# A change to a kernel

A Trainium2 kernel in raw Bass. Each change is traced through the code before it is run; then its result is given, and at the end why.

## The inputs

From the reference program:

~~~python
D_MODEL = 1024
BATCH = 1
SEQ = 256
DEPTH = 2
N_MEM = 256
HEAD_DIM = 64
N_MEM_HEADS = 4
MEM_WIDTH = N_MEM_HEADS * HEAD_DIM
CONV_WIDTH = D_MODEL - MEM_WIDTH
CONV_K = 3
N_Q_HEADS = CONV_WIDTH // HEAD_DIM
N_KV_HEADS = 4
GROUP = N_Q_HEADS // N_KV_HEADS
Q_WIDTH = N_Q_HEADS * HEAD_DIM
KV_WIDTH = N_KV_HEADS * HEAD_DIM
A_PROJ = 3 * CONV_WIDTH + MEM_WIDTH
B_PROJ = Q_WIDTH + MEM_WIDTH
WINDOW = 128
BLOCK = 128
REL_BUCKETS = 32
REL_MAX_DIST = 128
D_FF = ((8 * D_MODEL + 3 * 256 - 1) // (3 * 256)) * 256
N_A = DEPTH // 2
N_B = DEPTH - N_A
EPS = 1e-5
N_MIXERS = 2
N_ML_LAYERS = (DEPTH + 1) // 2
N_NSA_LAYERS = DEPTH // 2
RMS_EPS = 1e-6
LN_EPS = 1e-6
NEG_INF = -1e30
ML_INNER = 2 * D_MODEL
ML_HEADS = 4
ML_DH = ML_INNER // ML_HEADS
ML_CONV = 4
ML_QKV_BLK = 4
ML_NBLK = ML_INNER // ML_QKV_BLK
ML_CHUNK = 64
NSA_HEADS = 16
NSA_GROUPS = 4
NSA_HPG = NSA_HEADS // NSA_GROUPS
NSA_DK = 64
NSA_DV = 64
NSA_INNER = NSA_HEADS * NSA_DV
ROPE_DIM = NSA_DK // 4
def setup_inputs(seed=0):
    out = dict(first_inputs(seed))
    for name, value in second_inputs(seed + 1).items():
        if name != "x":
            out[name + "_2"] = value
    return out
def setup_inputs(seed=0):
    import zlib
    import numpy as np
    out = dict(_drawn_inputs(seed))
    spreads = {}
    factors = {'kv_norm': 3.934,
     'b_sinks': 6.75,
     'mem_norm': 7.967,
     'ml_conv_b_2': 3.077,
     'ml_ln_w_2': 5.395,
     'ml_skip_2': 8.0,
     'nsa_norm_2': 8.0,
     'nsa_b_gate_2': 8.0,
     'nsa_cmp_pe_2': 4.659,
     'final_norm_2': 2.957}
    for name, (base, spread) in spreads.items():
        noise = np.random.default_rng([zlib.crc32(name.encode()), seed]).standard_normal(out[name].shape)
        drawn = base * np.exp(spread * noise) if base else spread * noise
        out[name] = __import__('jax').numpy.asarray(drawn.astype(out[name].dtype))
    for name, factor in factors.items():
        out[name] = (out[name] * factor).astype(out[name].dtype)
    return out
~~~

## The kernel

This version passes the check below. Parts that the changes do not touch are left out, as marked.

~~~python
from contextlib import ExitStack
import numpy as np
import concourse.bass as bass
from concourse import mybir
F32 = mybir.dt.float32
F32R = mybir.dt.float32r
ALU = mybir.AluOpType
ACT = mybir.ActivationFunctionType
AX_X = mybir.AxisListType.X
P = 128
T = 256
D = 1024
KC = D // P
HD = 64
# ... lines 15 to 21 left out
ML_HEADS = 4
ML_CH = 16
ML_SCALE = 512 ** -0.5
NCMP = 15
RING = 6
RAW = 3
AHEAD = 4
# ... lines 29 to 38 left out
        self.u, self.n, self.bank, self.free = u, n, bank, free
_units = 0
_chunks = []
def _plan(entries, banks):
    global _units
    out = {}
    for i, e in enumerate(entries):
        if e[0] == "out":
            out[e] = _units
            _units += 1
            continue
        bank = banks[len(out) % len(banks)] if isinstance(banks, list) else banks(e)
        last = [c.n for c in _chunks if c.bank == bank]
        c = Chunk(_units, len(_chunks), bank, last[-1] + 1 if last else 0)
        _chunks.append(c)
        out[e] = c
        _units += 2 if e[0] in ("V", "vs", "vw") else 1
    return out
def _trip(j):
    return [("u", j), ("b", j), ("c", j)]
A_PRE = [("qm", 0), ("qm", 1)] + _trip(0) + [("K", 0, 0), ("K", 0, 1), ("V", 0)]
A_FILL = [_trip(1), [("K", 1, 0), ("K", 1, 1)], _trip(2), [("V", 1)], _trip(3), _trip(4), _trip(5)]
B_PRE = [("K", 0), ("K", 1), ("V", 0), ("q", 0), ("q", 1)]
B_FILL = [[("q", i // 2 + 2)] if i % 2 == 1 else [] for i in range(12)]
N_PRE = [("kc", 0), ("kc", 1), ("vc", 0), ("vc", 1), ("ks", 0), ("ks", 1), ("kw", 0), ("kw", 1), ("vs",), ("vw",),
# ... lines 64 to 68 left out
OUT_ORDER = [("out", k) for k in range(KC)]
# ... lines 70 to 75 left out
PA = _plan(A_PRE + _flat(A_FILL), [1, 3, 7])
PA_OUT = _plan(OUT_ORDER, [])
PF0 = _plan(FFN_ORDER, _ffn_bank)
PB = _plan(B_PRE + _flat(B_FILL), [1, 3, 7])
PB_OUT = _plan(OUT_ORDER, [])
PF1 = _plan(FFN_ORDER, _ffn_bank)
# ... lines 82 to 85 left out
    if kind == "x":
        return 4 + c % 3
    return (3, 7)[c - Z_LATE] if c in Z_EARLY else 5 + c if c < 2 else (5, 3)[c % 2]
# ... lines 89 to 100 stand in the diff
DRAIN = 5
OUT_FROM = {0: 7, 4: 17, 20: 17}
Y_A_SLOTS = [0, 1, 2, 3, 6, 4, 5, 7]
# ... lines 104 to 108 left out
Y_OF_PAIR = [Y_A_SLOTS.index(6), Y_A_SLOTS.index(7)] + [Y_B + i for i in range(8)] + [Y_N + i for i in range(8)]
# ... lines 110 to 120 left out
def build(nc, xT, memT, stream, cols_d, ident_d, causal_d, bias_d, swamask_d, rope_d, perm_d, sel_d, bd_d, wif_d,
          gatew_d, w1_d, w2_d, out):
    with ExitStack() as ctx:
        def sem(name):
            return ctx.enter_context(nc.semaphore(name))
# ... lines 126 to 148 left out
        Rm = own("Rm", [P, T])
        std = own("std", [P, T])
        cols = own("cols", [P, NCOLS])
        ident = own("ident", [P, P])
        ones = own("ones", [P, P])
        causal = own("causal", [P, P])
        rope = own("rope", [P, 2, T])
        perm = own("perm", [P, P])
        sel4 = own("sel4", [4, 4, P])
        w2 = own("w2", [P, 2, HD])
# ... lines 159 to 174 left out
        E = region(16384)
        F = region(12 * 384 * 4)
# ... lines 177 to 180 left out
        gatew = place("gatew", E + 13824, [P, KC, 48])
# ... lines 182 to 197 left out
        biasm = place("biasm", F, [P, 12, 384])
        swamask = place("swamask", Dr + 4096, [P, 384])
# ... lines 200 to 230 left out
        blk = place("blk", F, [P, 2, 16, 4, NCMP])
# ... lines 232 to 240 left out
        h1 = place("h1", E + 11264, [P, 2, 4 * NCMP])
        n_y = place("n_y", E + 11776, [P, T])
        n_e = place("n_e", E + 12800, [P, 2, T])
        kcmp = place("kcmp", E + 14848, [P, 2, NCMP])
        vcmp = place("vcmp", E + 14976, [NCMP, 4, HD])
        ps = ctx.enter_context(nc.psum_tensor("ps", [P, 8, 512], F32))
        def col(name, i=0, n=1, rows=slice(0, P)):
            if name == "final1*ml":
                return gain2[:, i:i + 1]
            a = COLS[name][0] + i
# ... lines 251 to 257 stand in the diff
        proj_taken = sem("proj_taken")
        consts_set = sem("consts_set")
        sq_summed, rt_ready, coef_ready, probs2_ready = (
            sem("sq_summed"), sem("rt_ready"), sem("coef_ready"), sem("probs2_ready"))
        sq_added = sem("sq_added")
        q_cos = sem("q_cos")
        gain2_ready, ms_ready = sem("gain2_ready"), sem("ms_ready")
        x_ready, sq_ready, sumsq_ready, std_ready, rms_ready = (
            sem("x_ready"), sem("sq_ready"), sem("sumsq_ready"), sem("std_ready"), sem("rms_ready"))
        hi_ready, lo_ready = sem("hi_ready"), sem("lo_ready")
        rrow_turned, rcol_ready = sem("rrow_turned"), sem("rcol_ready")
        silu_ready, prod_ready, yhi_ready, y_ready = (
            sem("silu_ready"), sem("prod_ready"), sem("yhi_ready"), sem("y_ready"))
        bias_ready = sem("bias_ready")
        scores_ready, rowmax_ready, exp_ready, probs_ready, turned, pT_copied, pT2_copied, head_out = (
            sem("scores_ready"), sem("rowmax_ready"), sem("exp_ready"), sem("probs_ready"), sem("turned"),
            sem("pT_copied"), sem("pT2_copied"), sem("head_out"))
        conv_ready, xconv_ready, qk_ready, qk_copied, vT_ready, vT_copied, vt_ready, vt_copied = (
            sem("conv_ready"), sem("xconv_ready"), sem("qk_ready"), sem("qk_copied"), sem("vT_ready"),
            sem("vT_copied"), sem("vt_ready"), sem("vt_copied"))
        gsum_ready, g_negabs, g_exp, g_ln, g_ready, g_m, g_em_ready, g_turned, gcol_ready = (
            sem("gsum_ready"), sem("g_negabs"), sem("g_exp"), sem("g_ln"), sem("g_ready"), sem("g_m"),
            sem("g_em_ready"), sem("g_turned"), sem("gcol_ready"))
        mS, mB, m_e, m_w, m_mask, m_em, m_s, m_num, m_den, m_sq, m_var, m_v, m_std, m_done, v_centred = (
            sem(n) for n in ("mS", "mB", "m_e", "m_w", "m_mask", "m_em", "m_s", "m_num", "m_den", "m_sq", "m_var",
                             "m_v", "m_std", "m_done", "v_centred"))
        q_turned, q_roped, gw_ready, cols_landed = (
            sem("q_turned"), sem("q_roped"), sem("gw_ready"), sem("cols_landed"))
        glog_ready, gexp_ready, gates_ready, glog_done = (
            sem("glog_ready"), sem("gexp_ready"), sem("gates_ready"), sem("glog_done"))
        blk_ready, h1_sum, h1_ready, cmp_sum, cmp_ready = (
            sem("blk_ready"), sem("h1_sum"), sem("h1_ready"), sem("cmp_sum"), sem("cmp_ready"))
        acc_done, z_exp, z_den, z_inv, z_silu = (sem(n) for n in ("acc_done", "z_exp", "z_den", "z_inv", "z_silu"))
        dve_chain, act_chain = sem("dve_chain"), sem("act_chain")
        out_stored = sem("out_stored")
        def z_of(c):
            return zlo[:, c, :] if c < 8 else zhi[:, c - 8, :]
        NEEDS = {}
        for c in range(2):
            NEEDS["mem", 0, c] = PA["K", 0, 1].n + 1
# ... lines 298 to 300 left out
        for c in range(8):
            NEEDS["nsa", 0, c] = PN["q", c].n + 1
        class Chain:
            def __init__(self, eng, s):
                self.eng, self.sem, self.n, self.loop = eng, s, 0, 0
            def __call__(self, ins):
                ins.then_inc(self.sem, 1)
                self.n += 1
                self.eng.wait_ge(self.sem, self.n + self.loop)
        block = ctx.enter_context(nc.Block())
        @block.sync
        def _(sp):
            sp.dma_start(raw[:, 0, :], stream[0]).then_inc(landed[0], 16)
            sp.dma_start(cols[:], cols_d).then_inc(cols_landed, 16)
            for p in range(4):
                sp.dma_start(x[:, 2 * p:2 * p + 2, :], xT[:, 2 * p:2 * p + 2, :]).then_inc(x_landed[p], 16)
            for u in range(1, RAW):
                sp.dma_start(raw[:, u % RAW, :], stream[u]).then_inc(landed[u % RAW], 16)
            def load(u, s):
                sp.wait_ge(wl_ready, u - RAW + 1)
                sp.dma_start(raw[:, s % RAW, :], stream[u]).then_inc(landed[s % RAW], 16)
# ... lines 322 to 332 stand in the diff
            for u in range(UNITS // RING * RING, UNITS):
                load(u, u)
            for p in range(4):
                sp.wait_ge(x_ready, 29 + p)
                sp.dma_start(out[:, 2 * p:2 * p + 2, :], x[:, 2 * p:2 * p + 2, :]).then_inc(out_stored, 16)
            sp.wait_ge(out_stored, 64)
        @block.tensor
        def _(pe):
# ... lines 341 to 346 left out
            def project_to(u, s, bank, free, hx, first=None):
                if free is not None:
                    pe.wait_ge(proj_taken, free)
                weights(u)
                for k in range(KC):
                    if first is not None:
# ... lines 353 to 397 left out
            def turn_r(r, norm, bank):
                pe.wait_ge(rms_ready, norm + 1)
                for st in range(2):
                    mm = pe.transpose(ps[:, bank, st:st + 1], r[0:1, st * P:st * P + P], ident[0:1, 0:1])
                mm.then_inc(rrow_turned, 1)
            def attend(a, b, plan, fills, hx, out_plan, y0, slots):
                done = 0
                for i in range(a, b + DRAIN):
                    if i < b:
                        scores(i)
                    kind, c = kind_at(fills, i - a - 1)
                    if plan is PN and kind == "q":
                        rope_turn(4 + c, 7, T)
                    if a <= i - 3 < b:
                        turn(i - 3)
                    if a <= i - 4 < b:
# ... lines 414 to 419 stand in the diff
                for k in range(done, KC):
                    out_unit(k, out_plan, y0, slots, b, plan)
            def out_unit(k, out_plan, y0, slots, b, plan):
                if k == 0:
                    pe.wait_ge(exp_ready, b)
                    pe.wait_ge(proj_taken, max(c.n for c in plan.values()) + 1)
                pe.wait_ge(y_ready, y0 + k + 1)
                accumulate(out_plan["out", k], out_plan["out", k], slots[k], k == 0, k == KC - 1)
            def fill(i, plan, fills, hx):
                for e in fills[i]:
                    kind, c = kind_at(fills, i - 1)
                    if plan is PN and kind == "q":
                        pe.wait_ge(rt_ready, c - 1)
                    if e[0] == "V":
                        project_tokens(plan[e], hxm)
                    else:
                        project(plan[e], hxm if e[0] == "K" else hx)
            def scores(t):
                kind, layer, i = TASKS[t]
                c, par = i // 2, i % 2
                rows = slice(HD * par, HD * par + HD)
# ... lines 441 to 450 left out
                elif kind == "swa":
                    for st in range(2):
                        mm = pe.matmul(sa[:, st * P:st * P + P + st * P], qm[rows, c, st * P:st * P + P],
# ... lines 454 to 459 stand in the diff
                        o = slice(st * P, st * P + P + st * P)
                        pe.matmul(sa[:, o], nqr[rows, c, tok], ks[rows, kc, 0:P + st * P], start=True, stop=True)
                        pe.matmul(sb[:, o], nqr[rows, c, tok], kw[rows, kc, 0:P + st * P], start=True, stop=True)
                        mm = pe.matmul(sa[:, 384 + NCMP * st:384 + NCMP * st + NCMP], nq[rows, c, tok],
                                       kcmp[rows, kc, :], start=True, stop=True)
                mm.then_inc(scores_ready, 1)
            def turn(t):
# ... lines 467 to 472 stand in the diff
                        pe.wait_ge(pT2_copied, t - NSA[0])
                elif t >= 2:
                    pe.wait_ge(pT_copied, t - 1)
                pr = prob[:, t % 3, :]
                if kind == "mem":
                    for st in range(2):
                        for mt in range(2):
                            mm = pe.transpose(ps[:, 4 + t % 2, mt * T + st * P:mt * T + st * P + P],
                                              pr[:, st * T + mt * P:st * T + mt * P + P], ident[:])
                else:
                    for b in range(2 if kind == "nsa" else 1):
                        for k in range(3):
                            mm = pe.transpose(ps[:, 4 + (b if kind == "nsa" else t % 2), k * P:k * P + P],
                                              pr[:, b * 416 + k * P:b * 416 + k * P + P], ident[:])
                    if kind == "nsa":
                        for st in range(2):
                            mm = pe.transpose(ps[0:NCMP, 4 + st, 384:512],
                                              pr[:, 384 + NCMP * st:384 + NCMP * st + NCMP], ident[:])
                mm.then_inc(turned, 1)
            def head(t):
# ... lines 493 to 496 left out
                if par == 0 and kind == "nsa" and c >= 1:
# ... lines 498 to 500 left out
                rows = slice(HD * par, HD * par + HD)
# ... lines 502 to 504 left out
                if kind == "mem":
                    if layer == 0:
                        pe.wait_ge(proj_taken, PA["V", 0].n + 1)
                    h = i
                    for mt in range(2):
                        mm = pe.matmul(o, mv[:, layer, mt, h * HD:h * HD + HD], pt[:, mt * T:mt * T + T],
                                       start=(mt == 0), stop=(mt == 1))
                elif kind == "swa":
                    g = 2 * (c // 3) + par
                    pe.matmul(o, vb[:, 0, g * HD:g * HD + HD], pt[:, 0:T], start=True, stop=False)
                    mm = pe.matmul(o1, vb[:, 1, g * HD:g * HD + HD], pt[:, T:T + P], start=False, stop=True)
                else:
                    pe.wait_ge(pT2_copied, t - NSA[0] + 1)
                    g = 2 * (c // 4) + par
                    gc = slice(g * HD, g * HD + HD)
# ... lines 520 to 523 left out
                    cmp_p = pt[0:NCMP, :].rearrange("p (s c) -> p s c", s=2)[:, :, 384:512]
                    mm = pe.matmul(o, vcmp[:, g, :], cmp_p, start=False, stop=True)
                mm.then_inc(head_out, 1)
            def ffn(plan, norm, y0, hs):
                u0, n0 = plan["g", 0].u, plan["g", 0].n
                project(plan["g", 0], hxa, 8 * hs)
                project(plan["up", 0], hxa)
                sumsq(0, norm)
                project(plan["g", 1], hxa)
                project(plan["up", 1], hxa)
# ... lines 534 to 547 left out
            for j, e in enumerate(A_PRE):
                if e[0] == "V":
                    project_tokens(PA[e], hxm)
                elif e[0] == "K":
# ... lines 552 to 565 stand in the diff
            sumsq(0, 3)
            project_tokens(PB["V", 0], hxb)
            turn_r(R, 3, 4)
            project(PB["q", 0], hxa, 32)
            project(PB["q", 1], hxa)
            attend(SWA[0], MEM_B[1], PB, B_FILL, hxa, PB_OUT, Y_B, range(KC))
# ... lines 572 to 583 left out
            def gate_sums(c):
# ... lines 585 to 594 left out
                for st in range(2):
                    mm = pe.transpose(ps[:, 7, st * P:st * P + P], vTc[:, c % 2, st * P:st * P + P], ident[:])
                mm.then_inc(vt_ready, 1)
            for c in range(ML_CH + 2):
                if c < ML_CH:
                    project(PM["x", c], hxa, 48 if c == 0 else None)
                else:
                    project(PM["z", c - ML_CH], hxa)
                if c == 1:
                    sumsq(0, 5)
                if c == 2:
                    sumsq(1, 6)
                    for z in Z_EARLY:
                        project(PM["z", z], hxa)
# ... lines 609 to 613 left out
                if c == 3:
                    pe.wait_ge(proj_taken, PM["z", Z_EARLY[1]].n + 1)
# ... lines 616 to 618 left out
            def ml_scores(h):
                if h >= 2:
                    pe.wait_ge(m_s, h - 1)
                for c in range(4):
                    pe.matmul(ps[:, h % 2, 0:T], mkk[:, 4 * h + c, 0:P], mq[:, 4 * h + c, :], start=(c == 0),
                              stop=(c == 3))
                for c in range(4):
                    mm = pe.matmul(ps[:, h % 2, T:T + P], mkk[:, 4 * h + c, P:T], mq[:, 4 * h + c, P:T],
                                   start=(c == 0), stop=(c == 3))
                mm.then_inc(mS, 1)
            def ml_rows(h):
                if h >= 1:
                    pe.wait_ge(m_em, h)
# ... lines 632 to 637 stand in the diff
            mm.then_inc(g_turned, 1)
            pe.wait_ge(vt_copied, ML_CH)
            pe.wait_ge(g_em_ready, 1)
# ... lines 641 to 662 left out
            def gate_chunks(a, b):
                for c in range(a, b):
                    project(PM["z", c], hxa)
            def ml_out(a, b):
                for c in range(a, b):
                    pe.wait_ge(y_ready, Y_ML + c + 1)
                    u = PM_OUT["out", c]
# ... lines 670 to 677 stand in the diff
                gate_chunks(*Z_BEHIND[h])
                if h == ML_HEADS - 1:
                    pe.wait_ge(proj_taken, PM["z", Z_LATE - 1].n + 1)
# ... lines 681 to 683 left out
            def rope_turn(r, bank, at):
                e = (("ks", 0), ("ks", 1), ("kw", 0), ("kw", 1))[r] if r < 4 else ("q", r - 4)
                pe.wait_ge(proj_taken, PN[e].n + 1)
                if 2 <= r < 6:
                    pe.wait_ge(q_roped, r - 1)
                src = (ks[:, 0, :], ks[:, 1, :], kw[:, 0, :], kw[:, 1, :])[r] if r < 4 else nq[:, r - 4, :]
                pe.matmul(ps[:, bank, at:at + T], perm[:], src, start=True, stop=True).then_inc(q_turned, 1)
            def compress(kv, t0, t1):
                if t0 == 0:
                    pe.wait_ge(blk_ready, kv + 1)
                for t in range(t0, t1):
                    mm = pe.matmul(ps[:, 1 + kv, 0:4 * NCMP], w1[:, kv, t, :],
# ... lines 696 to 698 left out
            def compress_out(kv):
                pe.wait_ge(h1_ready, kv + 1)
                if kv == 1:
                    pe.wait_ge(cmp_ready, 1)
                for g in range(4):
                    h1g = h1[:, kv, g * NCMP:g * NCMP + NCMP]
                    if kv == 0:
                        rows = slice(HD * (g % 2), HD * (g % 2) + HD)
                        mm = pe.matmul(ps[rows, 4, g // 2 * NCMP:g // 2 * NCMP + NCMP], w2[:, 0, :], h1g,
                                       start=True, stop=True)
                    else:
                        mm = pe.matmul(ps[0:NCMP, 4, HD + g * HD:2 * HD + g * HD], h1g, w2[:, 1, :],
                                       start=True, stop=True)
                mm.then_inc(cmp_sum, 1)
            for j, e in enumerate(N_PRE):
                if e[0] in ("vs", "vw"):
                    project_tokens(PN[e], hxa)
                else:
                    project(PN[e], hxa, 56 if j == 0 else None)
# ... lines 718 to 728 left out
                if j == 9:
                    pe.wait_ge(gw_ready, 1)
                    pe.wait_ge(proj_taken, PN["vs",].n + 1)
# ... lines 732 to 738 left out
                    mm.then_inc(glog_done, 1)
                if j == 11:
                    rope_turn(4, 0, 0)
# ... lines 742 to 749 stand in the diff
        @block.scalar
        def _(act):
            link = Chain(act, act_chain)
            def split(v):
                if v >= RING:
                    act.wait_ge(unit_done, v - RING + 1)
                act.wait_ge(landed[v % RAW], 16 * (v // RAW + 1))
                act.activation(wh[:, v % RING, :], raw[:, v % RAW, :], ACT.Copy).then_inc(wh_ready, 1)
            def ahead(u):
                if u + AHEAD < UNITS:
                    split(u + AHEAD)
            def ahead_in_loop(i, s):
                v = s + AHEAD
# ... lines 763 to 769 left out
            def split_and_square(src, hx, gain, rnd=None, landed=None):
                for p in range(4):
                    if landed is not None:
                        act.wait_ge(landed[p], 16)
                    if rnd is not None:
                        act.wait_ge(x_ready, 4 * rnd + p + 1)
                    if hx is not None:
                        for k in (2 * p, 2 * p + 1):
                            act.activation(hx[:, k, 0, :], src[:, k, :], ACT.Copy, scale=col(gain, k))\
                                .then_inc(hi_ready, 1)
                    act.activation(xsq[:, 2 * p:2 * p + 2, :], src[:, 2 * p:2 * p + 2, :], ACT.Square)\
                        .then_inc(sq_ready, 1)
            def highs(src, hx, gain):
                for k in range(KC):
                    act.activation(hx[:, k, 0, :], src[:, k, :], ACT.Copy, scale=col(gain, k)).then_inc(hi_ready, 1)
# ... lines 785 to 788 left out
            def attend(a, b, plan, fills, out_plan):
                done = 0
                for i in range(a, b + DRAIN):
                    if a <= i - 4 < b:
                        copy_turned(i - 4)
                    if i - DRAIN >= a and (i - DRAIN) % 2 == 1:
                        head_high(i - DRAIN)
                    if a <= i - 2 < b and TASKS[a][0] == "nsa":
                        normalise_window(i - 2)
                    if a <= i - 1 < b:
                        exps(i - 1)
                    for e in (fills[i - a - 1] if 1 <= i - a <= len(fills) else []):
                        if e[0] == "c":
                            high(t_y[:], e[1], e[1])
                        if e[0] == "z":
                            act.wait_ge(proj_taken, plan[e].n + 1)
                            act.activation(n_e[:, e[1] % 2, :], zs[:, e[1], :], ACT.Exp, scale=-1.0)\
                                .then_inc(z_exp, 1)
                    for e in (fills[i - a] if i - a < len(fills) else []):
                        ahead_of(plan[e], e)
                    if i - a >= OUT_FROM[a]:
                        ahead(out_plan["out", done])
                        done += 1
                for k in range(done, KC):
                    ahead(out_plan["out", k])
# ... lines 814 to 839 left out
            def normalise_window(t):
                act.wait_ge(coef_ready, t - NSA[0] + 1)
# ... lines 842 to 845 left out
            def copy_turned(t):
# ... lines 847 to 851 left out
                if kind == "nsa":
                    act.activation(pT[0:NCMP, t % 2, 384:512], ps[0:NCMP, 4, 384:512], ACT.Copy)
                bank = 4 if kind == "nsa" else 4 + t % 2
                act.activation(pT[:, t % 2, 0:n], ps[:, bank, 0:n], ACT.Copy).then_inc(pT_copied, 1)
                if kind == "nsa":
                    act.activation(pT[0:NCMP, t % 2, 896:1024], ps[0:NCMP, 5, 384:512], ACT.Copy)
                    act.activation(pT[:, t % 2, 512:896], ps[:, 5, 0:384], ACT.Copy).then_inc(pT2_copied, 1)
            def head_high(t):
                kind, layer, i = TASKS[t]
                c = i // 2 + (6 if kind == "mem" else 0)
                if kind == "nsa":
# ... lines 863 to 870 left out
            def high(src, slot, m):
                act.wait_ge(prod_ready, m + 1)
                act.activation(y[:, slot, 0, :], src, ACT.Copy).then_inc(yhi_ready, 1)
            def ffn(plan, norm, m0, rnd, gain):
                u0, n0 = plan["g", 0].u, plan["g", 0].n
# ... lines 876 to 893 left out
                        ahead_in_loop(i, s0 + 3 * j + 2)
                ahead(u0 + 3 * FC - 1)
# ... lines 896 to 905 stand in the diff
                if j == 1:
                    split_and_square(mem, hxm, "mem_norm")
# ... lines 908 to 911 left out
            attend(*MEM_A, PA, A_FILL, PA_OUT)
# ... lines 913 to 920 left out
            attend(SWA[0], MEM_B[1], PB, B_FILL, PB_OUT)
# ... lines 922 to 929 left out
            for c in range(ML_CH + 2):
                if c < ML_CH:
                    ahead(PM["x", c].u)
                    if c == 2:
                        for z in Z_EARLY:
                            ahead(PM["z", z].u)
# ... lines 936 to 939 left out
                elif c < ML_CH + 2:
                    ahead(PM["z", c - ML_CH].u)
# ... lines 942 to 965 left out
            def gate_silu(c):
                act.wait_ge(proj_taken, PM["z", Z_LATE - 1].n + 1)
                if c >= 2:
                    act.wait_ge(prod_ready, M_ML + c - 1)
                act.activation(z_s[:, c % 2, :], z_of(c), ACT.Silu).then_inc(silu_ready, 1)
# ... lines 971 to 998 left out
            for j, e in enumerate(N_PRE):
# ... lines 1000 to 1002 left out
                if j in (8, 11):
                    kv = int(j == 11)
                    act.wait_ge(h1_sum, kv + 1)
                    act.activation(h1[:, kv, :], ps[:, 1 + kv, 0:4 * NCMP], ACT.Silu).then_inc(h1_ready, 1)
# ... lines 1007 to 1013 left out
        def _(dve):
            link = Chain(dve, dve_chain)
            def low(s, wait):
                dve.wait_ge(wh_ready, wait)
                dve.tensor_tensor(wl[:, s % RING, :], raw[:, s % RAW, :], wh[:, s % RING, :].bitcast(F32),
                                  ALU.subtract).then_inc(wl_ready, 1)
# ... lines 1020 to 1030 left out
            def invert(norm, dst):
                dve.wait_ge(std_ready, norm + 1)
                dve.reciprocal(dst[:], std[:]).then_inc(rms_ready, 1)
                dve.wait_ge(rms_ready, norm + 1)
            def take_from(u, bank, dst, r, scale=None):
                dve.wait_ge(unit_done, u + 1)
                src = ps[:, bank, 0:T]
                if scale is None:
                    dve.tensor_tensor(dst, src, r[:], ALU.mult).then_inc(proj_taken, 1)
                else:
                    dve.scalar_tensor_tensor(out=dst, in0=src, scalar=scale, in1=r[:], op0=ALU.mult,
# ... lines 1042 to 1046 left out
            def take(c, dst, r, scale=None):
                take_from(c.u, c.bank, dst, r, scale)
            def take_tokens(c, dst):
                dve.wait_ge(unit_done, c.u + 2)
                for st in range(2):
                    mm = dve.tensor_scalar(dst[:, st, :], ps[:, c.bank, st * T:st * T + T], rcol[:, st:st + 1],
# ... lines 1053 to 1057 left out
            def residual(rnd, u_last, after=None):
                for p in range(4):
# ... lines 1060 to 1065 left out
                    if after is not None and p:
                        after(p - 1)
                if after is not None:
                    after(3)
                ahead(u_last)
            def low_part(src, slot, yi):
                dve.wait_ge(yhi_ready, yi + 1)
                dve.tensor_tensor(y[:, slot, 1, :], src, y[:, slot, 0, :].bitcast(F32), ALU.subtract)\
                    .then_inc(y_ready, 1)
            def attend(a, b, plan, fills, take_fill, out_plan):
                nsa = TASKS[a][0] == "nsa"
                taken = 0
                for i in range(a, b + DRAIN):
                    done = i - DRAIN if i - DRAIN >= a and (i - DRAIN) % 2 == 1 else None
                    if done is not None and nsa:
                        gate_pair(done)
                    t = i if i < b else None
                    u = i - 2 if a <= i - 2 < b else None
                    if nsa:
                        maxima_and_probs(None, u)
                        u = None
                    if done is not None:
                        head_low(done)
                    kind, c = kind_at(fills, i - a - 2)
                    if nsa and kind == "z":
                        dve.wait_ge(z_den, c + 1)
                        dve.reciprocal(n_e[:, c % 2, :], n_e[:, c % 2, :]).then_inc(z_inv, 1)
                    last = fills[i - a - 1] if 1 <= i - a <= len(fills) else []
                    for e in last:
                        take_fill(e)
                    maxima_and_probs(t, u)
                    kind, c = kind_at(fills, i - a - 1)
                    if nsa and kind == "q":
# ... lines 1099 to 1104 stand in the diff
                        ahead(out_plan["out", taken])
                        taken += 1
                for k in range(taken, KC - 1):
                    ahead(out_plan["out", k])
            def maxima_and_probs(t, u):
# ... lines 1110 to 1116 left out
                kt = TASKS[t][0] if t is not None else None
                ku, _, iu = TASKS[u] if u is not None else (None, 0, 0)
# ... lines 1119 to 1122 left out
                if ku:
                    v = u % 3
                    n = 6 if ku == "nsa" else 2
# ... lines 1126 to 1128 left out
                elif kt == "swa":
                    ht = swa_head(TASKS[t][2])
                    sa = ps[:, 2 * b, 0:384]
                    mark("biased", dve.tensor_tensor(sa, sa, biasm[:, ht, :], ALU.add))
                elif kt == "nsa":
                    both = ps[:, 2 * b:2 * b + 2, :]
                    diag = both.rearrange("p a (i c) -> p a i c", c=T)[:, :, :, 0:P]
                    dve.tensor_tensor(diag, diag, causal[:].unsqueeze(1).unsqueeze(1).to_broadcast([P, 2, 2, P]),
                                      ALU.add)
                    cm = ps[:, 2 * b, 384:384 + 2 * NCMP]
                    mark("biased", dve.tensor_tensor(cm, cm, col("cmpmask", 0, 2 * NCMP), ALU.add))
# ... lines 1140 to 1149 left out
                elif kt == "nsa":
# ... lines 1151 to 1159 left out
                elif ku == "nsa":
# ... lines 1161 to 1169 left out
                if ku == "nsa":
                    dve.wait_ge(coef_ready, u - NSA[0] + 1)
# ... lines 1172 to 1187 left out
            def head_low(t):
                kind, layer, i = TASKS[t]
                c = i // 2 + (6 if kind == "mem" else 0)
                low_part(n_y[:] if kind == "nsa" else ps[:, 6, 0:T], c, Y_OF_PAIR[t // 2])
            def ffn(plan, norm, si0, y0, rnd, u_last, gain, stage):
                residual(rnd, u_last, lambda p: lows(x, hxa, gain, stage, (2 * p, 2 * p + 1)))
                u0 = plan["g", 0].u
# ... lines 1195 to 1206 left out
                up(u0 + 1, plan["up", 0].n, 0, si0, y0)
# ... lines 1208 to 1210 left out
                up(u0 + 3, plan["up", 1].n, 1, si0 + 1, y0 + 1)
                ahead(u0 + 4)
                shift, s0 = divmod(u0 + 5, RING)
                n0 = plan["g", 0].n
# ... lines 1215 to 1226 left out
            dve.memset(cu[:, 0:2], 0.0)
            dve.memset(eps[:, 2:3], 1.0).then_inc(consts_set, 1)
            dve.wait_ge(cols_landed, 16)
# ... lines 1230 to 1238 stand in the diff
                    take_tokens(c, mv[:, e[1], :, :])
                elif e[0] == "K":
                    take(c, mk[:, e[1], e[2], :], Rm)
                elif e[0] == "qm":
                    take(c, qm[:, e[1], :], R, scale=SCALE)
                else:
                    take(c, {"u": t_u, "b": t_b, "c": t_c}[e[0]][:], R)
# ... lines 1246 to 1256 left out
                low_part(t_y[:], j, Y_A_SLOTS.index(j))
            for j, e in enumerate(A_PRE):
                if e == ("K", 0, 0):
                    ahead(PA[e].u)
                    invert(1, Rm)
                    take_from(PA[e].u, PA[e].bank, mk[:, 0, 0, :], Rm)
                    continue
                ahead_of(PA[e], e)
                if e == ("V", 0):
                    take_rcol(0, 4)
# ... lines 1267 to 1276 stand in the diff
            ahead(PB["K", 0].u)
            ahead(PB["K", 1].u)
            invert(3, R)
# ... lines 1280 to 1285 left out
            for c in range(2):
                ahead(PB["q", c].u)
                take(PB["q", c], qm[:, c, :], R, scale=SCALE)
            def take_b(e):
                take(PB[e], qm[:, e[1], :], R, scale=SCALE)
            attend(SWA[0], MEM_B[1], PB, B_FILL, take_b, PB_OUT)
# ... lines 1292 to 1309 left out
            for c in range(ML_CH + 3):
                if c < ML_CH:
                    xp = xpad[:, c % 2, :]
                    ch = PM["x", c]
                    ahead(ch.u)
                    if c == 0:
# ... lines 1316 to 1319 left out
                        invert(6, Rm)
                        link(dve.tensor_tensor(Rm[:], Rm[:], R[:], ALU.mult))
                    if c >= 2:
                        dve.wait_ge(vT_ready, c - 1)
                    take_from(ch.u, ch.bank, xp[:, 3:T + 3], Rm)
# ... lines 1325 to 1335 left out
                    if c == 2:
                        for z in Z_EARLY:
                            ahead(PM["z", z].u)
                            take(PM["z", z], z_of(z), Rm)
# ... lines 1340 to 1350 left out
                if ML_CH <= c < ML_CH + 2:
                    ahead(PM["z", c - ML_CH].u)
            dve.wait_ge(gsum_ready, 1)
            dve.tensor_scalar(g_i[:], ps[0:4, 3, 0:T], col("bif", rows=slice(0, 4)), None, ALU.add)
            link(dve.tensor_scalar(g_f[:], ps[32:36, 3, 0:T], col("bif", rows=slice(32, 36)), None, ALU.add))
            link(dve.tensor_scalar(g_n[:], g_f[:], -1.0, None, ALU.mult))
# ... lines 1357 to 1362 stand in the diff
            link(dve.memset(g_f[:], 1.0))
            link(dve.tensor_tensor_scan(g_F[:], g_f[:], g_n[:], 0.0, ALU.mult, ALU.add))
# ... lines 1365 to 1383 left out
            def gate_chunks(a, b):
                for c in range(a, b):
                    ahead(PM["z", c].u)
                    take(PM["z", c], z_of(c), Rm)
            def gated(a, b):
                for c in range(a, b):
# ... lines 1390 to 1396 left out
                            .then_inc(prod_ready, 1)
                    if c >= 1:
# ... lines 1399 to 1406 stand in the diff
                if h + 1 < ML_HEADS:
                    decays(h + 1)
                gate_chunks(*Z_BEFORE[h])
                if h == ML_HEADS - 1:
                    gated(0, 3)
                if h + 1 < ML_HEADS:
# ... lines 1413 to 1421 left out
                gate_chunks(*Z_BEHIND[h])
                if h == ML_HEADS - 1:
# ... lines 1424 to 1430 left out
                if h == ML_HEADS - 1:
# ... lines 1432 to 1438 left out
                if h == ML_HEADS - 1:
# ... lines 1440 to 1446 left out
            residual(4, PM_OUT["out", ML_CH - 1], lambda p: lows(x, hxa, "nsa", 7, (2 * p, 2 * p + 1)))
            def rotate(r, bank, at):
                src = (ks[:, 0, :], ks[:, 1, :], kw[:, 0, :], kw[:, 1, :])[r] if r < 4 else nq[:, r - 4, :]
                dst = src if r < 4 else nqr[:, r - 4, :]
                dve.wait_ge(q_turned, r + 1)
                dve.tensor_tensor(rt[:], ps[:, bank, at:at + T], rope[:, 1, :], ALU.mult)
                link(dve.tensor_tensor(dst, src, rope[:, 0, :], ALU.mult))
                dve.tensor_tensor(dst, dst, rt[:], ALU.add).then_inc(q_roped, 1)
                dve.wait_ge(q_roped, r + 1)
            def blocks(kv, kc):
                view = kraw[:, kc, :].rearrange("p (b a q) -> p a b q", a=8, q=2)
                for par in range(2):
                    rows = slice(HD * par, HD * par + HD)
                    pos = col("pe", 32 * kv, 32, rows).rearrange("p (a q) -> p a q", q=2)
                    for q in range(2):
                        for th in range(2):
                            e = dve.tensor_tensor(
                                blk[HD * q:HD * q + HD, kv, 8 * th:8 * th + 8, 2 * kc + par, :],
                                view[rows, :, th:th + NCMP, q],
                                pos[:, 8 * th:8 * th + 8, q].unsqueeze(2).to_broadcast([HD, 8, NCMP]), ALU.add)
                return e
            for j, e in enumerate(N_PRE):
                c = PN[e]
# ... lines 1470 to 1479 left out
                elif e[0] == "q":
                    take(c, nq[:, e[1], :], R, scale=SCALE)
                elif j:
                    take(c, {"kc": kraw, "vc": kraw, "ks": ks, "kw": kw}[e[0]][:, e[1], :], R)
# ... lines 1484 to 1503 left out
            link(e)
            rotate(4, 0, 0)
# ... lines 1506 to 1513 stand in the diff
                else:
                    take(PN[e], zs[:, e[1], :], R)
            attend(*NSA, PN, N_FILL, take_n, PN_OUT)
# ... lines 1517 to 1520 left out
        def _(pool):
            def sum_squares(n):
                for p in range(1, 4):
                    pool.wait_ge(sq_ready, 4 * n + p + 1)
                    q = xsq2 if n == 6 else xsq
                    if p > 1:
                        pool.wait_ge(sq_added, 2 * n + p - 1)
                    e = nc.gpsimd.tensor_tensor(q[:, 0:2, :], q[:, 0:2, :], q[:, 2 * p:2 * p + 2, :], ALU.add)
# ... lines 1529 to 1538 stand in the diff
            pool.dma_start(bdv[:], bd_d[:, 2]).then_inc(bd_landed, 16)
            sum_squares(6)
            pool.wait_ge(sumsq_ready, 7)
            pool.dma_start(wif[:], wif_d).then_inc(wif_landed, 16)
            for h in range(ML_HEADS):
# ... lines 1544 to 1549 left out
            sum_squares(7)
            for i in range(len(N_FILL) + 1):
# ... lines 1552 to 1556 left out
                if kind == "q":
                    pool.wait_ge(proj_taken, PN[e].n + 1)
                    nc.gpsimd.tensor_tensor(nqr[:, e[1], :], nq[:, e[1], :], rope[:, 0, :], ALU.mult)\
# ... lines 1560 to 1567 left out
def stream_units(a):
# ... lines 1569 to 1586 left out
    def head_cols(heads):
        return np.concatenate([np.arange(h * HD, h * HD + HD) for h in heads])
    w = a["a_w_in"][0]
    for e in A_PRE + _flat(A_FILL):
# ... lines 1591 to 1629 left out
def lay_out(a):
# ... lines 1631 to 1673 left out
    rope = np.zeros((P, 2, T), f)
    rope[:, 0] = 1
    perm = np.zeros((P, P), f)
# ... lines 1677 to 1694 left out
    gatew = np.asarray(a["nsa_w_in_2"])[0][:, 3584:3632].reshape(KC, P, 48).transpose(1, 0, 2)
    w1 = np.asarray(a["nsa_cmp_w1_2"])[0].reshape(2, 16, P, P).transpose(2, 0, 1, 3)
    w2 = np.asarray(a["nsa_cmp_w2_2"])[0].transpose(1, 0, 2)
# ... lines 1698 to 1717 left out
~~~

## The check

Each version is built for the chip and then run in the instruction-level simulator with its race detector on. The run must end, and the outputs must be finite and agree with the reference within bounds. A version can fail by a data race, a semaphore race, a deadlock, NaN or inf, wrong values, a read of memory that it has not written, or a refusal by the build. The simulator fills memory that was never written with NaN and refuses most reads of bytes that still belong to an earlier tile.

## Change 1, to the kernel above

~~~diff
--- before.py
+++ after.py
@@ -89,12 +89,12 @@
 PM = _plan([("x", c) for c in range(3)] + [("z", c) for c in Z_EARLY] + [("x", c) for c in range(3, ML_CH)]
            + [("z", c) for c in range(Z_LATE)], _ml_bank)
 PM_OUT = _plan([("out", c) for c in range(ML_CH)], [])
-PN = _plan(N_PRE, [5, 6, 7])
+PN = _plan(N_PRE, lambda e: 2 if e == N_PRE[3] else 5 + (N_PRE.index(e) - (N_PRE.index(e) > 3)) % 3)
 PN.update(_plan(_flat(N_FILL), [7]))
 PN_OUT = _plan(OUT_ORDER, [])
 UNITS = _units
-Z_BEFORE = [(2, 4), (5, 7), (8, 10), (11, 14)]
-Z_BEHIND = [(4, 5), (7, 8), (10, 11), (14, 14)]
+Z_BEFORE = [(2, 4), (5, 7), (8, 11), (12, 14)]
+Z_BEHIND = [(4, 5), (7, 8), (11, 12), (14, 14)]
 TASKS = ([("mem", 0, i) for i in range(4)] + [("swa", 0, i) for i in range(12)]
          + [("mem", 1, i) for i in range(4)] + [("nsa", 0, i) for i in range(16)])
 MEM_A, SWA, MEM_B, NSA = (0, 4), (4, 16), (16, 20), (20, 36)
@@ -251,7 +251,7 @@
             return cols[rows, a:a + n]
         landed = [sem(f"landed{i}") for i in range(RAW)]
         x_landed = [sem(f"x_landed{i}") for i in range(4)]
-        mem_landed, consts_landed = sem("mem_landed"), sem("consts_landed")
+        mem_landed, ident_landed, consts_landed = sem("mem_landed"), sem("ident_landed"), sem("consts_landed")
         bias_landed, bd_landed, wif_landed, w1_landed = (
             sem("bias_landed"), sem("bd_landed"), sem("wif_landed"), sem("w1_landed"))
         wh_ready, wl_ready, unit_done = sem("wh_ready"), sem("wl_ready"), sem("unit_done")
@@ -322,11 +322,7 @@
             sp.dma_start(mem[:], memT).then_inc(mem_landed, 16)
             for u in range(RAW, RING):
                 load(u, u)
-            for dst, src in ((ident[:], ident_d), (causal[:], causal_d), (rope[:], rope_d), (perm[:], perm_d),
-                             (sel4[:], sel_d), (w2[:], w2_d), (gatew[:], gatew_d)):
-                sp.dma_start(dst, src).then_inc(consts_landed, 16)
-            sp.dma_start(biasm[:], bias_d).then_inc(bias_landed, 16)
-            sp.dma_start(swamask[:], swamask_d).then_inc(bias_landed, 16)
+            sp.dma_start(ident[:], ident_d).then_inc(ident_landed, 16)
             with sp.Fori(1, UNITS // RING) as i:
                 for s in range(RING):
                     load(RING * i + s, s)
@@ -414,6 +410,8 @@
                         head(i - 4)
                     if i - a < len(fills):
                         fill(i - a, plan, fills, hx)
+                    if plan is PN and i - a == 1:
+                        compress_out(1)
                     if i - a >= OUT_FROM[a]:
                         out_unit(done, out_plan, y0, slots, b, plan)
                         done += 1
@@ -454,6 +452,8 @@
                                        kb[rows, c // 3, 0:P + st * P], start=True, stop=True)
                 else:
                     pe.wait_ge(q_roped, 5 + c)
+                    if t == NSA[0] + 1:
+                        pe.wait_ge(h1_ready, 2)
                     kc = c // 4
                     for st in range(2):
                         tok = slice(st * P, st * P + P)
@@ -467,6 +467,7 @@
                 kind, layer, i = TASKS[t]
                 pe.wait_ge(probs_ready, t + 1)
                 if kind == "nsa":
+                    pe.wait_ge(cmp_ready, 2)
                     pe.wait_ge(probs2_ready, t - NSA[0] + 1)
                     pe.wait_ge(pT_copied, t)
                     if t > NSA[0]:
@@ -552,14 +553,15 @@
                     project(PA[e], hxm, 8 if e == ("K", 0, 0) else None)
                 else:
                     project(PA[e], hxa, 0 if j == 0 else None)
-                if j == 1:
+                if j == 0:
                     sumsq(0, 0)
                 if e == ("K", 0, 0):
                     sumsq(2, 1)
                 if e[0] == "V":
-                    pe.wait_ge(consts_landed, 16 * 7)
+                    pe.wait_ge(ident_landed, 16)
                     turn_r(Rm, 1, 4)
             attend(*MEM_A, PA, A_FILL, hxa, PA_OUT, 0, Y_A_SLOTS)
+            pe.wait_ge(consts_landed, 16 * 6)
             ffn(PF0, 2, Y_FFN0, 2)
             project(PB["K", 0], hxb, 24)
             project(PB["K", 1], hxb)
@@ -632,6 +634,7 @@
                 pe.matmul(ps[:, 2, 0:T], sel4[:, h, :], g_M[:], start=True, stop=True)
                 pe.matmul(ps[:, 2, T:2 * T], sel4[:, h, :], g_em[:], start=True, stop=True).then_inc(mB, 1)
             ml_scores(0)
+            ml_scores(1)
             pe.wait_ge(g_ready, 1)
             for st in range(2):
                 mm = pe.transpose(ps[:, 3, T + 4 * st:T + 4 * st + 4], g_g[0:4, st * P:st * P + P], ident[0:4, 0:4])
@@ -670,8 +673,9 @@
                     accumulate(u, u, c % 4, c == 0, c == ML_CH - 1)
             ml_rows(0)
             for h in range(ML_HEADS):
+                if 0 < h < ML_HEADS - 1:
+                    ml_scores(h + 1)
                 if h + 1 < ML_HEADS:
-                    ml_scores(h + 1)
                     ml_rows(h + 1)
                 gate_chunks(*Z_BEFORE[h])
                 ml_values(h)
@@ -742,8 +746,7 @@
                     pe.wait_ge(glog_ready, 1)
                     compress_out(0)
             rope_turn(5, 3, 0)
-            compress_out(1)
-            pe.wait_ge(cmp_ready, 2)
+            pe.wait_ge(cmp_ready, 1)
             pe.wait_ge(q_roped, 6)
             attend(*NSA, PN, N_FILL, hxa, PN_OUT, Y_N, range(KC))
             sumsq(0, 8)
@@ -896,10 +899,11 @@
             split(0)
             act.wait_ge(cols_landed, 16)
             split_and_square(x, hxa, "mix0", landed=x_landed)
-            for v in range(1, AHEAD):
-                split(v)
+            split(1)
+            split(2)
             act.wait_ge(consts_set, 2)
             root(0, 0)
+            split(3)
             act.wait_ge(mem_landed, 16)
             for j, e in enumerate(A_PRE):
                 ahead_of(PA[e], e)
@@ -1099,6 +1103,10 @@
                         dve.wait_ge(q_turned, 5 + c)
                         dve.wait_ge(q_roped, 4 + c)
                         dve.tensor_tensor(rt[:], ps[:, 7, T:2 * T], rope[:, 1, :], ALU.mult).then_inc(rt_ready, 1)
+                    if nsa and i - a == 1:
+                        dve.wait_ge(cmp_sum, 2)
+                        dve.tensor_copy(vcmp[:].rearrange("p g d -> p (g d)"), ps[0:NCMP, 4, HD:5 * HD])\
+                            .then_inc(cmp_ready, 1)
                     for e in (fills[i - a] if i - a < len(fills) else []):
                         ahead_of(plan[e], e)
                     if i - a >= OUT_FROM[a]:
@@ -1230,9 +1238,10 @@
             low(0, 1)
             lows(x, hxa, "mix0", 0)
             dve.tensor_tensor(gain2[:], col("final1", 0, KC), col("ml", 0, KC), ALU.mult).then_inc(gain2_ready, 1)
-            for v in range(1, AHEAD):
-                low(v, v + 1)
+            low(1, 2)
+            low(2, 3)
             invert(0, R)
+            low(3, 4)
             def take_a(e):
                 c = PA[e]
                 if e[0] == "V":
@@ -1267,10 +1276,10 @@
                 take_a(e)
                 if j == 1:
                     lows(mem, hxm, "mem_norm", 1)
-            dve.wait_ge(consts_landed, 16 * 7)
+            attend(*MEM_A, PA, A_FILL, take_a, PA_OUT)
+            dve.wait_ge(consts_landed, 16 * 6)
             link(dve.tensor_copy(gwh[:], gatew[:]))
             dve.tensor_tensor(gwl[:], gatew[:], gwh[:].bitcast(F32), ALU.subtract).then_inc(gw_ready, 1)
-            attend(*MEM_A, PA, A_FILL, take_a, PA_OUT)
             ffn(PF0, 2, S_FFN0, Y_FFN0, 0, PA_OUT["out", 7], "ffn0", 2)
             residual(1, PF0["out", FC - 1], lambda p: lows(x, hxb, "kv", 3, (2 * p, 2 * p + 1)))
             dve.wait_ge(bias_ready, 1)
@@ -1357,6 +1366,8 @@
             dve.tensor_tensor(g_n[:], g_n[:], g_f[:], ALU.min).then_inc(g_negabs, 1)
             dve.wait_ge(vt_copied, ML_CH)
             centre(ML_HEADS - 1)
+            for c in range(2):
+                take(PM["z", c], z_of(c), Rm)
             dve.wait_ge(g_ln, 1)
             link(dve.tensor_scalar(g_n[:], g_f[:], 0.0, None, ALU.min))
             link(dve.tensor_tensor(g_n[:], g_n[:], g_e[:], ALU.subtract))
@@ -1399,8 +1410,6 @@
                         low_part(z_y[:, (c - 1) % 2, :], (c - 1) % 4, Y_ML + c - 1)
                         if c < ML_CH:
                             ahead(PM_OUT["out", c - 1])
-            for c in range(2):
-                take(PM["z", c], z_of(c), Rm)
             decays(0)
             weigh(0)
             for h in range(ML_HEADS):
@@ -1506,8 +1515,6 @@
             dve.wait_ge(cmp_sum, 1)
             dve.tensor_copy(kcmp[:].rearrange("p k c -> p (k c)"), ps[:, 4, 0:2 * NCMP]).then_inc(cmp_ready, 1)
             rotate(5, 3, 0)
-            dve.wait_ge(cmp_sum, 2)
-            dve.tensor_copy(vcmp[:].rearrange("p g d -> p (g d)"), ps[0:NCMP, 4, HD:5 * HD]).then_inc(cmp_ready, 1)
             def take_n(e):
                 if e[0] == "q":
                     take(PN[e], nq[:, e[1], :], R, scale=SCALE)
@@ -1529,10 +1536,16 @@
                     e.then_inc(sq_added if p < 3 else sq_summed, 1)
             sum_squares(0)
             sum_squares(1)
+            for dst, src in ((causal[:], causal_d), (rope[:], rope_d), (perm[:], perm_d), (sel4[:], sel_d),
+                             (w2[:], w2_d), (gatew[:], gatew_d)):
+                pool.dma_start(dst, src).then_inc(consts_landed, 16)
+            sum_squares(2)
+            pool.dma_start(biasm[:], bias_d).then_inc(bias_landed, 16)
+            pool.dma_start(swamask[:], swamask_d).then_inc(bias_landed, 16)
             pool.wait_ge(bias_landed, 32)
             nc.gpsimd.tensor_tensor(biasm[:], biasm[:], swamask[:].unsqueeze(1).to_broadcast([P, 12, 384]),
                                     ALU.add).then_inc(bias_ready, 1)
-            for n in range(2, 6):
+            for n in range(3, 6):
                 sum_squares(n)
             pool.wait_ge(x_ready, 16)
             pool.dma_start(bdqk[:], bd_d[:, 0:2]).then_inc(bd_landed, 16)
~~~

### Trace

1. Hunks in order.
   - PN plan: `("vc",1)` goes to bank 2, the other N_PRE entries go to 5 + reduced index % 3, and Z_BEFORE/Z_BEHIND move z10 and z11.
   - New semaphore `ident_landed`. SP keeps only the ident load.
   - PE `attend`: `compress_out(1)` at i-a==1 (bank 4). `scores` for NSA task 1 waits `h1_ready` 2, and `turn` waits `cmp_ready` 2.
   - PE start: `sumsq(0, 0)` moves to j==0, `ident_landed` 16 is waited before `turn_r`, and `consts_landed` 96 before the FFN.
   - PE ML: `ml_scores(1)` is hoisted, and the loop issues heads 2 and 3. The wait before NSA attend becomes `cmp_ready` 1.
   - ACT and DVE start: the third split and low move behind root and invert.
   - DVE: vcmp copy inside attend, gatew copy after MEM_A attend, z0/z1 takes earlier.
   - Pool: six constant DMAs after `sum_squares(1)`, bias DMAs after `sum_squares(2)`.

2. Plan arithmetic. `_plan` calls `banks(e)` for a non-list, so the lambda is legal. Indices 0..11 get 5,6,7,2,5,6,7,5,6,7,5,6, taking q0 and q1 as entries 10 and 11. `free` is computed from `_chunks` per bank, so it follows the new banks. The first fill in bank 7 waits for vw's take. Unit and chunk numbers do not move, since the entry order is unchanged.

3. Can PE write bank 2 at j=3 while ML data is still read there? Its `free` gives no cover. `project(PN[e], hxa, 56 if j == 0 else None)` gates on the highs and lows of the new x. The lows come from the callback of `residual(4, ...)`, the last batch after all four residual steps, behind all DVE work on ML. The body of the gate is left out, but the argument shows its base. Bank 2's next user is `compress(1, ...)`, behind `blk_ready` 2, and its blocks read kraw, filled by the vc takes. That orders the take before the overwrite.

4. Does the bank shift disturb the gate-logit matmul at j==9? That point waits for the vs take, and vs moves from bank 7 to 6 while vw moves from 5 to 7. If the logits sat in bank 7 they would now hit vw. However `compress_out(0)` writes bank 4 behind `pe.wait_ge(glog_ready, 1)`, which fits logits in bank 4, and the vs take scales by `rcol`, whose transposed row uses bank 4 elsewhere (`turn_r(R, 3, 4)`). The wait then protects bank 4 whatever bank vs has. The matmul line is left out, so this stays an inference.

5. Banks entering NSA attend. PE waits `q_roped` 6, so q0 (bank 5), q1 (bank 6) and the rope results in banks 0 and 3 have been read. Task 0 scores use banks 0 and 1. Bank 1's compression sum was read before `h1_ready` 1, which `compress_out(0)` waited for. Task 1 uses banks 2 and 3, and bank 2 may still be read by ACT's second Silu. The added `pe.wait_ge(h1_ready, 2)` orders that.

6. Bank 4 in attend. `compress_out(1)` waits `h1_ready` 2 and `cmp_ready` 1, so the kcmp columns are already copied. The matmul's start clears bits only. DVE then waits `cmp_sum` 2 and copies 15 × 256 values. The first `turn`, at i-a=3, waits `cmp_ready` 2 before overwriting bank 4. The first read of vcmp is in `head` at i-a=4, later on PE. vcmp starts at E+14976. n_e ends at 14848 and kcmp at 14968, so they stay apart.

7. Does the moved copy create a cycle at i-a=1?
   - PE order: scores(21), the rope turn of the preceding q if there is one, fill(1), compress_out(1).
   - fill(1) may wait for bank 7's previous take and, for q2, `rt_ready` 1.
   - DVE issues `take_fill` and the `rt` multiply before `dve.wait_ge(cmp_sum, 2)`.
   - fill(1)'s weights were split four units ahead, before this point.
   - ACT's second Silu was issued in N_PRE.

   No edge returns from compress_out(1) to a later DVE instruction. At i-a=2 and at the last trip the added clause is absent.

8. Start. PE projects unit 0, then sums squares with `sq_summed` from Pool. ACT needs that sum in `root(0, 0)` after splits 0, 1, 2, and PE reaches it with unit 0 only. DVE does low 1, low 2, invert, low(3, 4). ACT performs split(3) after root, which does not need DVE's invert. SP's load of unit 3 needs `wl_ready` 1, from low(0). Is `ones` set by then? `consts_set` precedes `low(0, 1)` on DVE, and PE's unit 0 needs that low. The chain has no loop.

9. Constants. Only ident is needed by PE through MEM_A, and `pe.wait_ge(ident_landed, 16)` precedes the transposes. There are six DMAs on `consts_landed`, and both waits are 16 * 6, the full total, so no partial completion can satisfy them. PE's waits cover sel4, perm and w2. DVE's cover causal, rope and gatew. Pool's own late rope read follows `proj_taken` of PN chunks, hence after DVE's wait.

10. Overlays. gatew occupies E+13824..15360 and now must survive until after MEM_A. FFN work follows DVE's gatew copy, because its hxa lows come later on DVE. A-phase tenants of E are left out. biasm stood in F from the start before, so loading it later narrows its life. swamask at Dr+4096 now lives during FFN0, and its DMA follows `sq_ready` 12, which follows residual 0 and so all of the A phase. FFN tenants of Dr are left out. `bias_ready` still precedes SWA, and Pool's bias add waits for 32, both DMAs.

11. ML scores. `ml_scores(1)` writes bank 1. `gate_sums` for the chunks needs copied q, k and v, and comes before `ml_scores(0)`. Its waits are partly left out, but that dependence covers head 1's operands and earlier drains of bank 1. In the loop h=0 issues none, h=1 issues 2 with `m_s` 1, and h=2 issues 3 with `m_s` 2. Each head is issued once, and `mS` reaches 4.

12. z chunks. Ranges are 2–4, 4–5, 5–7, 7–8, 8–11, 11–12, 12–14, then empty: each of 2..13 once and in order, the same tuples driving PE and DVE. z10 uses bank 5 and z11 bank 3, under `free` as before. The takes of z0 and z1 (banks 5, 6) keep `proj_taken` order, since nothing else is taken between the two positions in the printed lines. Their units were projected in the x loop at c=16 and 17, before PE's g_ln-dependent waits, so DVE does not block. `zlo` is written earlier; `vt_copied` 16 and `gsum_ready` precede it, and its placement is left out.

13. Weighing. The riskiest printed access is task 1's score write to bank 2 against ACT's Silu read, closed by `pe.wait_ge(h1_ready, 2)`. The bank 4 reuse is closed by `pe.wait_ge(cmp_ready, 2)`. The remaining risk is in unseen overlays (E at gatew, Dr at swamask, zlo), where a fault would be a data race. No printed line shows one, so the forecast is a pass.

Verdict before the run: it passes the check (chance of passing: 77 in 100).

### Result

The version passed the check.

## Why change 1 passed

A near version failed with a data race:

~~~text
PsumBankConflict: PSUM bank conflict (core 0): PE WRITE(ps) and the earlier Activation READ(ps) both use PSUM bank 2, partitions 0-31, and nothing orders them: the earlier instruction is Activation instruction #672 and engine PE is only synchronized with Activation instructions through #671.
Prior Instruction I-7024 : ACT Activation wait:S[h1_sum]>=2 out=[dt.float32@h1_143_set+60:[[120, 128], [1, 60]]] in=[dt.float32@ps_set+1024:[[4096, 128], [1, 60]], 0, 1, 0] func=ActivationFunctionType.Silu  update:S[h1_ready]++1
[cut]
~~~

From that version to this one:

~~~diff
--- before.py
+++ after.py
@@ -453,4 +453,6 @@
                 else:
                     pe.wait_ge(q_roped, 5 + c)
+                    if t == NSA[0] + 1:
+                        pe.wait_ge(h1_ready, 2)
                     kc = c // 4
                     for st in range(2):
@@ -1097,8 +1099,4 @@
                         take_fill(e)
                     maxima_and_probs(t, u)
-                    if nsa and i - a == 1:
-                        dve.wait_ge(cmp_sum, 2)
-                        dve.tensor_copy(vcmp[:].rearrange("p g d -> p (g d)"), ps[0:NCMP, 4, HD:5 * HD])\
-                            .then_inc(cmp_ready, 1)
                     kind, c = kind_at(fills, i - a - 1)
                     if nsa and kind == "q":
@@ -1106,4 +1104,8 @@
                         dve.wait_ge(q_roped, 4 + c)
                         dve.tensor_tensor(rt[:], ps[:, 7, T:2 * T], rope[:, 1, :], ALU.mult).then_inc(rt_ready, 1)
+                    if nsa and i - a == 1:
+                        dve.wait_ge(cmp_sum, 2)
+                        dve.tensor_copy(vcmp[:].rearrange("p g d -> p (g d)"), ps[0:NCMP, 4, HD:5 * HD])\
+                            .then_inc(cmp_ready, 1)
                     for e in (fills[i - a] if i - a < len(fills) else []):
                         ahead_of(plan[e], e)
~~~

Moving `compress_out(1)` from before the attention phase into trip `i - a == 1` took its `pe.wait_ge(h1_ready, kv + 1)` with it. In the starting kernel that wait made PE see ACT's second `Silu` finish before any NSA score. In the changed code the same wait comes after `scores(i)` of that trip, so task `NSA[0] + 1` could overwrite PSUM bank 2 during the `Silu` read of `ps[:, 1 + kv, 0:4 * NCMP]`, kv = 1. The added `if t == NSA[0] + 1: pe.wait_ge(h1_ready, 2)` restores the order.

The near version lacks it. Its message names that instruction: a read at `ps_set+1024`, which is bank 2 at 512 values per bank, output at `h1_143_set+60`, update of `h1_ready`, with PE synchronized one ACT instruction short. The PE write is likely the first score matmul into `sa`, which DVE reads as part of `both = ps[:, 2 * b:2 * b + 2, :]`. The rule, that two engines touching one bank and quadrant must be ordered, stands in the message and in the Trainium skill's PSUM page.

The near diff also moves the vcmp copy behind the `rt` multiply. If the first fill holds q2, the old place would block: PE waits for `rt_ready` before `compress_out(1)`, while DVE waits for `cmp_sum` 2 before giving it. That is not run, and `N_FILL` is left out.

On a chip. No chip run of this version is shown, and a pass in the simulator leaves that open.

The trace in hindsight. The forecast was right. Step 5 decided it: it named the `Silu` read of bank 2 and the `h1_ready` wait, exactly the pair of the near message. Step 7 added the order of the `rt` multiply before the `cmp_sum` wait. Step 3 (the gate of `project`), step 4 (the bank of the gate logits), step 10 (tenants of E and Dr), step 11 (waits inside `gate_sums`) and step 12 (placement of `zlo`) rested on left-out lines. The pass settles these doubts for the simulated run.

To carry over. When a PE block is moved later, list the waits it carried and check each PE instruction that now runs ahead of them for a PSUM bank another engine may still be reading; here the bank 2 scores needed the `h1_ready` wait back.
